# A change to a kernel

A Trainium2 kernel in raw Bass. Each change is traced through the code before it is run; then its result is given, and at the end why.

## The inputs

From the reference program:

~~~python
D_MODEL = 1024
BATCH = 1
SEQ = 512
DEPTH = 2
GLA_HEADS = 4
GLA_DK = 64
GLA_DV = 128
GLA_GATE_RANK = 16
GLA_GATE_TEMP = 16.0
GLA_CHUNK = 64
NSA_HEADS = 8
NSA_KV_GROUPS = 2
NSA_HPG = NSA_HEADS // NSA_KV_GROUPS
NSA_DH = 64
NSA_CMP_BLOCK = 32
NSA_CMP_STRIDE = 16
NSA_CMP_HIDDEN = 128
NSA_SEL_BLOCK = 64
NSA_TOPN = 16
NSA_WINDOW = 512
NSA_QBLOCK = 128
NSA_BRANCHES = 3
SGU_WIDTH = 2 * D_MODEL
SGU_GROUPS = 8
SGU_CHUNK = 128
FFN_HIDDEN = 4 * D_MODEL
NORM_EPS = 1e-6
NEG_BIG = -1e30
POS_BIG = 1e30
EVEN_PROJ_SIZES = (GLA_HEADS * GLA_DK, GLA_HEADS * GLA_DK, GLA_HEADS * GLA_DV, GLA_GATE_RANK, GLA_HEADS * GLA_DV, NSA_HEADS * NSA_DH, NSA_KV_GROUPS * NSA_DH, NSA_KV_GROUPS * NSA_DH, NSA_KV_GROUPS * NSA_DH, NSA_KV_GROUPS * NSA_DH, NSA_KV_GROUPS * NSA_DH, NSA_KV_GROUPS * NSA_DH, NSA_HEADS * NSA_BRANCHES)
EVEN_PROJ_WIDTH = sum(EVEN_PROJ_SIZES)
EVEN_MIX_WIDTH = GLA_HEADS * GLA_DV + NSA_HEADS * NSA_DH
DEPTH_2 = 1
HEAD_DIM = 64
N_HEADS_B = 4
def setup_inputs(seed=0):
    out = dict(first_inputs(seed))
    for name, value in second_inputs(seed + 1).items():
        if name != "x":
            out[name + "_2"] = value
    return out
def setup_inputs(seed=0):
    import zlib
    import numpy as np
    out = dict(_drawn_inputs(seed))
    spreads = {}
    factors = {'nsa_gate_b': 4.701,
     'o_ln_g': 3.8,
     'o_ln_b': 8.0,
     'b_ada_2': 6.216,
     'norm_mix_2': 8.0,
     'norm_ffn_2': 8.0,
     'norm_final_2': 2.781}
    for name, (base, spread) in spreads.items():
        noise = np.random.default_rng([zlib.crc32(name.encode()), seed]).standard_normal(out[name].shape)
        drawn = base * np.exp(spread * noise) if base else spread * noise
        out[name] = jnp.asarray(drawn.astype(out[name].dtype))
    for name, factor in factors.items():
        out[name] = (out[name] * factor).astype(out[name].dtype)
    return out
~~~

## The kernel

This version passes the check below. Parts that the changes do not touch are left out, as marked.

~~~python
from contextlib import ExitStack
import numpy as np
import concourse.bass as bass
from concourse import mybir
F32 = mybir.dt.float32
F32R = mybir.dt.float32r
I32 = mybir.dt.int32
ALU = mybir.AluOpType
ACT = mybir.ActivationFunctionType
AX = mybir.AxisListType
P = 128
SEQ, D = 512, 1024
NT = SEQ // P
DK = D // P
EPS = 1e-6
NEG = -1e30
TILE = 2048
HD = 64
# ... lines 19 to 23 left out
CMP_N, CMP_STRIDE, CMP_BLOCK = 31, 16, 32
# ... lines 25 to 33 left out
        self.engine, self.semaphore, self.n = engine, semaphore, 0
    def link(self, instruction):
        instruction.then_inc(self.semaphore, 1)
        self.n = self.n + 1
        self.engine.wait_ge(self.semaphore, self.n)
    def enter(self, it, links):
        self.base, self.links = self.n, links
# ... lines 41 to 45 left out
        self.first, self.count, self.unit, self.done, self.per = first, count, unit, done, per
E_IN = ("small", "gq", "gk", "gv0", "kc", "gv1", "nq0", "nq1", "ks_kw", "vs_vw", "gr0", "gr1")
# ... lines 48 to 58 left out
    for name, count, units in order:
# ... lines 60 to 64 left out
def program(nc, A, out):
    S, N_TILES, N_UNITS = plan()
    TWO_PIECES = tuple(E_IN.index(name) for name in ("small", "ks_kw", "vs_vw"))
    ctx = ExitStack()
    def loaded(n):
        return 16 * (n // 2 + 1) + 16 * sum(t <= n and t % 2 == n % 2 for t in TWO_PIECES)
# ... lines 71 to 81 left out
    with ctx:
# ... lines 83 to 95 left out
        w_raw = sb("w_raw", [P, 2, TILE])
        w_hi = sb("w_hi", [P, 2, TILE], F32R)
        w_lo = sb("w_lo", [P, 2, TILE], F32R)
# ... lines 99 to 101 left out
        ident = sb("ident", [P, P])
        ones = sb("ones", [P, P])
        causal = sb("causal", [P, P])
        cols = sb("cols", [P, 174])
        col_bias = sb("col_bias", [P, 2, DK])
        col_mod = sb("col_mod", [P, 4, DK])
        small = sb("small", [P, 64])
        ss = sb("ss", [P, 16])
        rstd = sb("rstd", [P, 16])
        root = sb("root", [P, 17])
# ... lines 112 to 115 left out
        col_gain = cols[:, 0:48].rearrange("p (g k) -> p g k", g=6)
# ... lines 117 to 127 left out
        W_, M_, R_, E_, X_, Y_ = 0, 4, 20, 24, 34, 66
        work = place("work", [P, 2, SEQ], W_)
        const_rows = place("const_rows", [P, 3, P], W_)
        m = place("m", [P, NT, D], M_)
        row_gain = place("row_gain", [P, D], R_)
        x_hi = place("x_hi", [P, DK, SEQ], X_, F32R)
        x_lo = place("x_lo", [P, DK, SEQ], X_ + 16, F32R)
# ... lines 135 to 216 left out
        ps = ctx.enter_context(nc.psum_tensor("ps", [P, 8, 512], F32))
        ps_flat = ps[:, :, :].rearrange("p b c -> p (b c)")
        def sem(name):
            return ctx.enter_context(nc.semaphore(name))
        w_loaded = [sem("w_loaded_even"), sem("w_loaded_odd")]
        w_hi_ready, w_lo_ready = sem("w_hi_ready"), sem("w_lo_ready")
        mm_done, bank_free = sem("mm_done"), sem("bank_free")
        acc_free, h2_ready = sem("acc_free"), sem("h2_ready")
        x_loaded, consts_loaded, gains_loaded = [sem(f"x_loaded{t}") for t in range(NT)], sem("consts_loaded"), sem("gains_loaded")
        consts_turned, consts_taken, mod_rows_loaded = sem("consts_turned"), sem("consts_taken"), sem("mod_rows_loaded")
        e_loaded, rows_loaded = sem("e_loaded"), sem("rows_loaded")
        ws_loaded, bs_loaded = sem("ws_loaded"), sem("bs_loaded")
        x_squares = sem("x_squares")
        squares, xs_ready = sem("squares"), sem("xs_ready")
        xt_done, x_hi_ready, x_ready = sem("xt_done"), sem("x_hi_ready"), sem("x_ready")
# ... lines 232 to 259 left out
        ada_rows, ada_spread, ada_mod, c_ready = sem("ada_rows"), sem("ada_spread"), sem("ada_mod"), sem("c_ready")
        ws_summed = sem("ws_summed")
        h_ready, gate_used, y_value, y_hi_ready, cmp_loaded, cmp_x_ready, cmp_back = (sem(x) for x in (
# ... lines 263 to 269 stand in the diff
        w_e, w_eo = rows(A["e_w_in"][0]), rows(A["e_w_out"][0])
        w_f1, w_f2 = [rows(A["ffn_w1"][l]) for l in range(2)], [rows(A["ffn_w2"][l]) for l in range(2)]
        w_o, w_oo = rows(A["o_w_in"][0]), rows(A["o_w_out"][0])
# ... lines 273 to 275 left out
        def by8(t, s):
            return t[:, s, :].rearrange("p (k c) -> p k c", k=8)
# ... lines 278 to 285 left out
        def h2_base(name):
            base = {"f0_0": 0, "f0_1": 12, "f0_2": 24, "f1_0": 32, "f1_1": 44, "f1_2": 56, "g_0": 64, "g_1": 76}
            return base[name]
        HALVED = ("e_out", "f0_down2", "o_out", "f1_down2", "s_out", "g_down1")
        def sum_done(pass_no, t):
            st = S[PASSES[pass_no]]
            if PASSES[pass_no] in HALVED:
                return st.done + st.count - 2 + ((1, 2, 3, 5) if pass_no == 10 else (1, 2, 4, 5))[t]
# ... lines 294 to 300 stand in the diff
            return ps[:, bank_, c:c + 256]
        mixed_after = {6: (0, 1), 7: (2, 3), 8: (4,), 9: (5, 6), 10: (7, 8), 11: (9,), 12: (10, 11), 13: (12, 13),
# ... lines 303 to 307 left out
        ada_column = {0: 0, 1: 1, 3: 2, 4: 3}
        N_UNITS_E = [(it, t, half) for it in range(4) for t in (3, 1, 2, 0) for half in range(2)]
# ... lines 310 to 316 stand in the diff
        lo_parts = {4: (11, 0), 5: (11, 1), 13: (12, 0), 14: (12, 1)}
        def r_during(u):
# ... lines 319 to 367 left out
        def _(sp):
            def load(n, slot, pieces):
                if not isinstance(n, int) or n >= 2:
                    sp.wait_ge(w_lo_ready, n - 1)
                for dst, src in pieces:
                    sp.dma_start(dst, src).then_inc(w_loaded[slot], 16)
# ... lines 374 to 383 left out
            def load_rows(name, w, first_chunk):
                st = S[name]
                def body(i, q, it):
                    s = (st.first + q) % 2
                    load(i + st.first, s, [(by2(w_raw, s), w[:, bass.ds(i * 2 + first_chunk, 2), :])])
                tiles(sp, st, body)
            def load_pairs(name, w, first_block):
                st = S[name]
                with sp.Fori(0, st.count // 2) as it:
                    for q, col in ((0, first_block * P), (1, DFF + first_block * P)):
                        s = (st.first + q) % 2
# ... lines 395 to 402 stand in the diff
                two = {"ks_kw": (KS, KW), "vs_vw": (VS, VW)}
                name, s = E_IN[i], i % 2
                if name == "small":
                    load(i, s, [(by8(w_raw, s)[:, :, P:208], w_e[:, :, GLR + RANK - 80:GLR + RANK]),
                                (by8(w_raw, s)[:, :, 208:256], w_e[:, :, NG + NG_COLS - 48:NG + NG_COLS])])
                elif name in two:
                    load(i, s, [(by8(w_raw, s)[:, :, q * P:(q + 1) * P], w_e[:, :, c:c + P])
# ... lines 410 to 418 stand in the diff
            row_load(24, 1, 48, A["b_ada_2"][0].rearrange("(k p) -> k p", p=P))
            row_load(72, 1, 16, A["o_ln_g"][0].rearrange("(k p) -> k p", p=P))
            row_load(0, 2, 16, A["o_ln_b"][0].rearrange("(k p) -> k p", p=P))
# ... lines 422 to 428 stand in the diff
                             A["nsa_cmp_w1"][0, x].rearrange("(a q) h -> q a h", q=P)).then_inc(cmp_loaded, 16)
            for i in range(4, len(E_IN)):
                load_e(i)
            for i, chunk in enumerate(E_OUT):
                n = S["e_out"].first + i
                load(n, n % 2, [(by2(w_raw, n % 2), w_eo[:, 2 * chunk:2 * chunk + 2, :])])
            sp.wait_ge(n_taken, N_N // 2)
            row(A["norm_g"][0, 1])
            load_cols("f0_up0", w_f1[0], 0)
            def mlp_loads(l, rows_before, h_before, src):
                load_rows(f"f{l}_down0", w_f2[l], 0)
                sp.wait_ge(h_ready, h_before)
# ... lines 441 to 450 left out
            sp.wait_ge(h_ready, 8)
# ... lines 452 to 455 left out
            sp.wait_ge(y_ready, 16)
# ... lines 457 to 474 left out
            for t in range(3):
                sp.wait_ge(final_done, t + 1)
                sp.dma_start(out[0, t * P:(t + 1) * P, :], m[:, t, :]).then_inc(stored, 16)
            sp.wait_ge(last_second, 1)
            sp.dma_start(out[0, 3 * P:4 * P, D // 2:D], m[:, 3, D // 2:D]).then_inc(stored, 16)
            sp.wait_ge(stored, 16 * 5)
        @block.gpsimd
        def _(pool):
            chain = Chain(pool, pool_chain)
            nc.gpsimd.memset(ident[:, :], 0.0).then_inc(pool_chain, 1)
# ... lines 485 to 491 left out
            chain.link(nc.gpsimd.affine_select(out=ident[:, :], in_=ident[:, :], compare_op=ALU.not_equal, fill=1.0,
                                               base=0, pattern=[[-1, P]], channel_multiplier=1))
            chain.link(nc.gpsimd.affine_select(out=causal[:, :], in_=causal[:, :], compare_op=ALU.is_ge, fill=NEG,
                                               base=0, pattern=[[-1, P]], channel_multiplier=1))
            nc.gpsimd.memset(small[:, 22:23], EPS)
            nc.gpsimd.memset(ones[:, :], 1.0).then_inc(consts_made, 1)
            chain.link(nc.gpsimd.affine_select(out=gla_mask[:, :], in_=gla_mask[:, :], compare_op=ALU.is_ge, fill=0.0,
                                               base=0, pattern=[[1, P]], channel_multiplier=-1))
            chain.link(nc.gpsimd.affine_select(out=gla_mask[:, CH:P], in_=gla_mask[:, CH:P], compare_op=ALU.is_ge,
                                               fill=0.0, base=-CH, pattern=[[0, CH]], channel_multiplier=1))
            nc.gpsimd.memset(am[:, :, :, :], 0.0)
            nc.gpsimd.memset(cmp_hid[:, :, :], 0.0)
            nc.gpsimd.memset(small[:, 21:22], 4.0 * EPS)
# ... lines 505 to 510 stand in the diff
                                            base=P * t - (CMP_BLOCK - 1), pattern=[[-CMP_STRIDE, 32]],
                                            channel_multiplier=1)
# ... lines 513 to 571 left out
            nc.gpsimd.iota(col_no[:, 0:256], pattern=[[1, 256]], base=0, channel_multiplier=0).then_inc(f_made, 1)
            nc.gpsimd.iota(col_no[:, 256:257], pattern=[[0, 1]], base=0, channel_multiplier=1).then_inc(f_made, 1)
# ... lines 574 to 578 left out
        def _(act):
            chain = Chain(act, act_chain)
            def split_hi(n, slot, arrived, used):
                act.wait_ge(w_loaded[slot], arrived)
                if not isinstance(used, int) or used > 0:
                    act.wait_ge(mm_done, used)
                nc.scalar.activation(w_hi[:, slot, :], w_raw[:, slot, :], ACT.Copy).then_inc(w_hi_ready, 1)
# ... lines 586 to 609 left out
            def square_m(t, e, src, dst):
                c = e % 16
                return nc.scalar.activation(dst, src, ACT.Square, scale=1.0 / 32.0, accum_out=ss[:, c:c + 1])
            def root_of(t, e, src, dst):
                c = e % 16
                chain.link(square_m(t, e, src, dst))
                nc.scalar.activation(root[:, c:c + 1], ss[:, c:c + 1], ACT.Sqrt, bias=small[:, 22:23]).then_inc(squares, 1)
            def root_table():
# ... lines 618 to 627 stand in the diff
                    act.wait_ge(xt_done, x_base(p, a) + (3, 4, 3, 4, 7, 8, 7, 8)[k])
                    if k in (2, 3, 6, 7) or (k >= 2 and p >= 4):
                        act.wait_ge(x_ready, x_base(p, a) + k - 1)
                    if p >= 4 and k % 2:
                        nc.scalar.activation(dst, src, ACT.Identity, scale=gain,
                                             bias=col_bias[:, p - 4, k:k + 1]).then_inc(x_hi_ready, 1)
                    elif p >= 4:
                        value = work[:, k // 2 % 2, 0:256]
                        chain.link(nc.scalar.activation(value, src, ACT.Identity, scale=gain, bias=col_bias[:, p - 4, k:k + 1]))
                        nc.scalar.activation(dst, value, ACT.Copy).then_inc(x_hi_ready, 1)
                    else:
                        nc.scalar.activation(dst, src, ACT.Copy, scale=gain).then_inc(x_hi_ready, 1)
# ... lines 640 to 643 left out
            def post(pass_no, e, partial, h_before, p):
# ... lines 645 to 657 left out
                def head_split_hi(i):
                    act.wait_ge(w_loaded[(n + i) % 2], loaded(n + i))
                    nc.scalar.activation(head_hi[p, i][:, :], w_raw[:, (n + i) % 2, :], ACT.Copy).then_inc(w_hi_ready, 1)
# ... lines 661 to 676 left out
                if p < 5:
                    split_hi(n + 2, n % 2, loaded(n + 2), st.done + st.count + 1)
# ... lines 679 to 682 left out
            def cload(dst, src, s=consts_loaded):
                act.dma_start(dst, src, allow_slow_non_contiguous=True).then_inc(s, 16)
            cload(const_rows[0:32, 0, :], A["norm_g"].rearrange("l (f two) (k p) -> two (l f) k p", two=2, p=P)[0], gains_loaded)
            act.wait_ge(consts_made, 1)
            root_table()
# ... lines 688 to 708 stand in the diff
            N_E = 3
            cload(b_forget[:, :], A["b_forget_2"][0].rearrange("(k o) -> k o", o=1), mod_rows_loaded)
            def take_in(x):
                i, f = e_unit(x)
                name, bank_ = E_IN[i], x % 3
                src = ps[:, bank_, :]
                act.wait_ge(mm_done, x + 1)
                if name == "small" and f == 0:
                    o = nc.scalar.activation(f_row[HD:P, :], src[HD:P, :], ACT.Copy)
                elif name == "small":
# ... lines 719 to 732 left out
                elif name in ("nq0", "nq1"):
                    for z in range(2):
                        r = slice(z * HD, (z + 1) * HD)
                        nc.scalar.activation(nq_s[r, 4 * (name == "nq1") + 2 * f + z, :], ps[r, bank_, :], ACT.Copy,
                                             scale=HD ** -0.5).then_inc(heads_hi, 1)
                    return
                elif name == "ks_kw":
                    if f == 0:
                        act.wait_ge(gla_mm, 2)
                    for g in range(2):
                        r, other = slice(g * HD, (g + 1) * HD), slice((1 - g) * HD, (2 - g) * HD)
                        nc.scalar.activation(key_hi[f][g][r, :], ps[r, bank_, :], ACT.Copy).then_inc(heads_hi, 1)
                        nc.scalar.activation(key_hi[f][g][other, :], ps[r, bank_, :], ACT.Copy).then_inc(heads_hi, 1)
# ... lines 746 to 752 left out
            def gate_logs():
                act.wait_ge(consts_taken, 3)
# ... lines 755 to 759 left out
                for b_ in range(2):
                    nc.scalar.activation(t1[:, b_, :], t1[:, b_, :], ACT.Ln, bias=1.0).then_inc(gla_pre, 1)
# ... lines 762 to 793 left out
            def ahead_of(x):
# ... lines 795 to 798 left out
                if x == 18:
                    act.wait_ge(gn_mm, 1)
                    nc.scalar.activation(gn_sum[:, :], ps[:, 4, :], ACT.Sqrt, scale=4.0 / P,
                                         bias=small[:, 21:22]).then_inc(gn_ms, 1)
# ... lines 803 to 862 left out
            def n_exp(u, z):
# ... lines 864 to 868 left out
                nc.scalar.activation(n_prob[:, u % 2, z, 0:nk], ps[:, 2 * (u % 2) + z, 0:nk], ACT.Exp, scale=-1.0,
                                     bias=n_stat(u)[:, z:z + 1], accum_out=n_stat(u)[:, 2 + z:3 + z]).then_inc(n_exped, 1)
# ... lines 871 to 1048 left out
            def take_filled(j):
# ... lines 1050 to 1059 left out
                elif name == "s_qkb":
                    nc.scalar.activation(q_kb[:, 2 * i + f, :], src, ACT.Copy,
                                         scale=HD ** -0.5 if i == 0 else 1.0).then_inc(bank_free, 1)
# ... lines 1063 to 1110 left out
            for part in range(2):
                st, base, up_base = S[f"g_up{part}"], h2_base(f"g_{part}"), 12 * part
                def turn(i, q, it, st=st, base=base, up_base=up_base, ahead=False):
                    if not ahead:
                        split_next(st, i, q, it)
                    for f in range(2):
                        if q == 0:
                            unit_wait(st, i, f)
                            act.wait_ge(h2_ready, it * 2 + (base + f + 1))
# ... lines 1120 to 1141 left out
            nc.scalar.activation(m[:, 2, :], m[:, 2, :], ACT.Copy, scale=rstd[:, 10:11]).then_inc(final_done, 1)
            first, second = slice(0, D // 2), slice(D // 2, D)
# ... lines 1144 to 1148 left out
            nc.scalar.activation(root[:, 11:12], ss[:, 12:13], ACT.Sqrt, bias=ss[:, 11:12]).then_inc(squares, 1)
            act.wait_ge(tail_gained, 2)
            act.wait_ge(tail_rstd, 2)
            nc.scalar.activation(m[:, 3, first], m[:, 3, first], ACT.Copy, scale=rstd[:, 11:12]).then_inc(last_first, 1)
# ... lines 1153 to 1155 left out
        def _(dve):
            chain = Chain(dve, dve_chain)
            def split_lo(n, slot):
                dve.wait_ge(w_hi_ready, n + 1)
                nc.vector.tensor_tensor(w_lo[:, slot, :], w_raw[:, slot, :], w_hi[:, slot, :].bitcast(F32),
                                        ALU.subtract).then_inc(w_lo_ready, 1)
# ... lines 1162 to 1171 left out
            def rooted(e):
                c = e % 16
                dve.wait_ge(squares, e + 1)
                chain.link(nc.vector.reciprocal(rstd[:, c:c + 1], root[:, c:c + 1]))
            def normed(t, e):
# ... lines 1177 to 1187 stand in the diff
                    dve.wait_ge(x_hi_ready, x_base(p, a) + k + 1)
                    if p >= 4 and k % 2:
                        rest = work[:, k // 2 % 2, 256:512]
                        chain.link(nc.vector.scalar_tensor_tensor(rest, turned_piece(p, a, k), col_gain[:, p, k:k + 1],
                                                                  hi.bitcast(F32), ALU.mult, ALU.subtract))
                        o = nc.vector.tensor_scalar(dst, rest, col_bias[:, p - 4, k:k + 1], None, ALU.add)
                    elif p >= 4:
                        o = nc.vector.tensor_tensor(dst, work[:, k // 2 % 2, 0:256], hi.bitcast(F32), ALU.subtract)
# ... lines 1196 to 1198 left out
                    o.then_inc(x_ready, 1)
            def head_split_lo(p, i):
                n = S[HEADS[p]].first + i
                dve.wait_ge(w_hi_ready, n + 1)
                nc.vector.tensor_tensor(head_lo[p, i][:, :], w_raw[:, n % 2, :], head_hi[p, i][:, :].bitcast(F32),
                                        ALU.subtract).then_inc(w_lo_ready, 1)
            def split_counted(n):
                dve.wait_ge(w_lo_ready, n)
                split_lo(n, n % 2)
# ... lines 1208 to 1211 left out
            def post(pass_no, e, partial, row_no, p):
                n = S[HEADS[p]].first
                dve.wait_ge(rows_loaded, 16 * row_no)
                def gained(t):
                    dve.wait_ge(squares, e + 2 * (t // 2) + t + 1)
# ... lines 1217 to 1239 left out
                normed(2, e + 6)
                normed(3, e + 7)
                turned_lo(p, 1)
                dve.wait_ge(w_lo_ready, n + 2)
                split_lo(n + 2, n % 2)
            def add_sum(pass_no, t):
                dve.wait_ge(mm_done, sum_done(pass_no, t))
# ... lines 1247 to 1274 stand in the diff
                    dve.wait_ge(gla_pre, b_ + 1)
                    chain.link(nc.vector.tensor_scalar(cum[:, b_, :], cum[:, b_, :], 0.0, None, ALU.min))
                    chain.link(nc.vector.tensor_tensor(cum[:, b_, :], cum[:, b_, :], t1[:, b_, :], ALU.subtract))
# ... lines 1278 to 1281 left out
                    nc.vector.tensor_tensor(k_end[:, b_, :].rearrange("p (n c) -> p n c", c=CH),
                                            c3[:, :, CH - 1:CH].broadcast_to([P, 8, CH]), c3,
                                            ALU.subtract).then_inc(gla_log, 1)
# ... lines 1285 to 1316 left out
            def cmp_max(w):
# ... lines 1318 to 1327 left out
                nc.vector.tensor_tensor(flat, flat, stat.unsqueeze(2).broadcast_to([P, 16, 32]),
                                        ALU.subtract).then_inc(cmp_less, 1)
# ... lines 1330 to 1349 left out
            def heads_low(x):
                bank_ = x % 3
# ... lines 1352 to 1358 left out
            def keys_low(x):
                bank_, f = x % 3, x - 16
                for g in range(2):
                    r, other = slice(g * HD, (g + 1) * HD), slice((1 - g) * HD, (2 - g) * HD)
                    dve.wait_ge(heads_hi, 8 + 4 * f + 2 * g + 2)
                    for dst in (r, other):
                        o = nc.vector.tensor_tensor(key_lo[f][g][dst, :], ps[r, bank_, :],
                                                    key_hi[f][g][r, :].bitcast(F32), ALU.subtract)
                o.then_inc(bank_free, 1)
# ... lines 1368 to 1376 stand in the diff
                if x == 5:
                    nc.vector.memset(state[:, :, 0, :], 0.0)
# ... lines 1379 to 1399 left out
                if x == 17:
# ... lines 1401 to 1403 left out
                    nc.vector.reciprocal(gn_sum[:, :], gn_sum[:, :]).then_inc(gn_rs, 1)
# ... lines 1405 to 1435 left out
            def n_take(pair):
                it, t, half = N_UNITS_E[2 * pair]
                toks = slice(t * P, (t + 1) * P)
# ... lines 1439 to 1441 left out
                nc.vector.tensor_tensor(lo, src, hi.bitcast(F32), ALU.subtract).then_inc(n_taken, 1)
# ... lines 1443 to 1449 left out
            def gla_part(hd):
                dve.wait_ge(gla_hi_ready, hd + 1)
                nc.vector.tensor_tensor(gla_lo[:, hd, :], o_gla[:, hd, :], gla_hi[:, hd, :].bitcast(F32),
                                        ALU.subtract).then_inc(gla_ready, 1)
            def split_lo_part(n, part):
                dve.wait_ge(w_hi_ready, n + 1)
                c = slice(part * TILE // 2, (part + 1) * TILE // 2)
                o = nc.vector.tensor_tensor(w_lo[:, n % 2, c], w_raw[:, n % 2, c], w_hi[:, n % 2, c].bitcast(F32), ALU.subtract)
                if part:
                    o.then_inc(w_lo_ready, 1)
# ... lines 1460 to 1489 left out
            def mlp_up(l, part):
                st = S[f"f{l}_up{part}"]
                columns = ada_taken_at.get((l, part), {})
                for i in range(st.count):
                    if part or i > 1:
                        split_next(st, i, i)
                    for f in range(2):
# ... lines 1497 to 1499 left out
                        blk = slice(i * 2 + f, i * 2 + f + 1)
# ... lines 1501 to 1748 left out
            def mg_part(f):
                dve.wait_ge(y_hi_ready, 16 + f + 1)
                nc.vector.tensor_tensor(mg_lo[:, f, :], gate_of(f), mg_hi[:, f, :].bitcast(F32),
                                        ALU.subtract).then_inc(mg_ready, 1)
# ... lines 1753 to 1775 left out
            def swiglu_pair(st, part, it, ahead):
                for q in range(2):
# ... lines 1778 to 1781 left out
                    for f in range(2):
                        blk, w_ = bass.ds(it * 2 + f, 1), work[:, f:f + 1, :]
# ... lines 1784 to 1788 left out
                        two_parts(h2_hi[:, blk, :], h2_lo[:, blk, :], w_).then_inc(h2_ready, 1)
# ... lines 1790 to 1810 left out
            def ended(t, cols, done):
# ... lines 1812 to 1814 left out
                nc.vector.tensor_tensor(h[:, t, cols], h[:, t, cols], m[:, t, cols], ALU.add).then_inc(h_ready, 1)
# ... lines 1816 to 1828 left out
            def rooted_for_act(e):
                c = e % 16
                dve.wait_ge(squares, e + 1)
                nc.vector.reciprocal(rstd[:, c:c + 1], root[:, c:c + 1]).then_inc(tail_rstd, 1)
# ... lines 1833 to 1841 left out
            nc.vector.tensor_scalar(m[:, 3, halves[1]], m[:, 3, halves[1]], rstd[:, 11:12], None,
                                    ALU.mult).then_inc(last_second, 1)
        @block.tensor
        def _(pe):
            def mm3(dst, a_hi, a_lo, b_hi, b_lo, start, stop_):
                nc.tensor.matmul(dst, a_hi, b_hi, start=start, stop=False)
                nc.tensor.matmul(dst, a_hi, b_lo, start=False, stop=False)
# ... lines 1849 to 1867 stand in the diff
                    c = (t % 2) * P
                    o = nc.tensor.transpose(turned_piece(p, t // 2, k)[:, c:c + P], m[:, t, k * P:(k + 1) * P], ident[:, :])
                    if t % 2:
                        o.then_inc(xt_done, 1)
            def head_tile(p, st, i, a, first, between=None):
                n, toks, base = st.first + i, slice(256 * a, 256 * a + 256), x_base(p, a)
                hi, lo = head_by8(head_hi, p, i), head_by8(head_lo, p, i)
                pe.wait_ge(w_hi_ready, n + 1)
                if first:
                    if a == 0:
                        pe.wait_ge(bank_free, st.unit + 2 * i + 2)
                    pe.wait_ge(w_lo_ready, n + 1)
                    begun = 0 if a else 3
                    for k, f in ([(k, f) for f in range(2) for k in range(begun)] +
                                 [(k, f) for k in range(begun, DK) for f in range(2)]):
                        pe.wait_ge(x_ready, base + max(k + 1, begun + f if begun else 1))
# ... lines 1884 to 1889 left out
                for f in range(2):
                    dst, blk = ps[:, (st.unit + 2 * i + f) % 4, toks], slice(f * P, (f + 1) * P)
# ... lines 1892 to 1898 left out
                pe.wait_ge(w_lo_ready, n + 1)
                for f in range(2):
                    dst, blk = ps[:, (st.unit + 2 * i + f) % 4, toks], slice(f * P, (f + 1) * P)
# ... lines 1902 to 1905 left out
            def turned_tile(st, i, source=None, q=None, after=None):
                s = (st.first + (i if q is None else q)) % 2
                pe.wait_ge(w_lo_ready, i + (st.first + 1))
                hi, lo = by8(w_hi, s), by8(w_lo, s)
                for f in range(2):
                    b_ = (st.unit + 2 * (i if q is None else q) + f) % 4
                    pe.wait_ge(bank_free, i * 2 + (st.unit + f + 1))
                    blk = slice(f * P, (f + 1) * P)
                    for k in range(DK):
                        if source is not None and f == 0:
                            pe.wait_ge(x_ready, DK * source + k + 1)
# ... lines 1917 to 1928 left out
            def straight_tile(st, i, q):
                s = (st.first + q) % 2
                pe.wait_ge(w_lo_ready, i + (st.first + 1))
                hi, lo = by8(w_hi, s), by8(w_lo, s)
                for t in range(NT):
# ... lines 1934 to 1936 left out
                    for k in range(DK):
                        toks = slice(t * P, (t + 1) * P)
# ... lines 1939 to 1942 left out
            def wide_tile(st, i):
                s, (j, part) = (st.first + i) % 2, divmod(i, 2)
                pe.wait_ge(w_lo_ready, st.first + i + 1)
                hi, lo = by4(w_hi, s), by4(w_lo, s)
                for t in range(NT):
                    toks = slice(t * P, (t + 1) * P)
# ... lines 1949 to 1992 left out
            def summed(name, pass_no, a_hi, a_lo, ready=None, base=0, by_token=False, before=None, order=(2, 3, 0, 1)):
                st = S[name]
                def part(i, t):
                    pe.wait_ge(w_lo_ready, st.first + i + 1)
                    last = pass_no == 10 and (i, t) == (st.count - 1, NT - 1)
                    if ready is not None:
                        pe.wait_ge(ready, i * 2 + (base + 2))
                    s, toks = (st.first + i) % 2, slice(t * P, (t + 1) * P)
                    hi, lo = by2(w_hi, s), by2(w_lo, s)
                    for half in range(2):
                        for kk in range(2):
                            k, cols = i * 2 + kk, slice(half * 512, half * 512 + 512)
# ... lines 2005 to 2026 left out
            pe.wait_ge(consts_made, 1)
            warm(8)
# ... lines 2029 to 2036 stand in the diff
                    nc.tensor.transpose(ps[:, 2 + which, 0:count], const_rows[0:count, which, :],
                                        ident[0:count, 0:count]).then_inc(consts_turned, 1)
# ... lines 2039 to 2047 stand in the diff
                if name == "small" and f == 1:
                    pe.wait_ge(bank_free, 4 + 1)
                    for t in range(NT):
                        o = nc.tensor.transpose(ps[:, bank_, t * 32:(t + 1) * 32], f_row[96:128, t * P:(t + 1) * P],
                                                ident[96:128, 96:128])
                elif name in ("gv0", "gv1", "vs_vw"):
                    for t in (2 * f, 2 * f + 1):
                        for k in range(DK):
                            toks = slice(t * P, (t + 1) * P)
                            o = mm3(ps[:, bank_, (t % 2) * 256:(t % 2) * 256 + 256], x_hi[:, k, toks], x_lo[:, k, toks],
                                    hi[:, k, :], lo[:, k, :], k == 0, k == DK - 1)
# ... lines 2059 to 2083 stand in the diff
                for b_ in range(2):
                    nc.tensor.matmul(ps[:, 6 + b_, :], w_gate[HD:HD + RANK, b_ * P:(b_ + 1) * P], f_row[HD:HD + RANK, :],
                                     start=True, stop=True).then_inc(gla_mm, 1)
# ... lines 2087 to 2099 left out
            def cmp_turn_back():
                pe.wait_ge(cmp_act, 1)
                n = HD + 2 * CMP_N
                nc.tensor.transpose(ps[:, 7, 320:320 + n], cmp_rows[0:n, :], ident[0:n, 0:n]).then_inc(cmp_back, 1)
# ... lines 2104 to 2137 left out
            def scores_gla(v):
                b_, t = divmod(v, 4)
                toks = slice(t * P, (t + 1) * P)
# ... lines 2141 to 2146 left out
            def turn_gla(v):
                b_, t = divmod(v, 4)
                toks = slice(t * P, (t + 1) * P)
                nc.tensor.transpose(ps[:, 3, P:2 * P], k_end[:, b_, toks], ident[:, :]).then_inc(gla_a, 1)
# ... lines 2151 to 2188 left out
            def gn_spreads():
                pe.wait_ge(gn_rs, 1)
                for hd in range(GLA_HEADS):
                    r = slice(32 * hd, 32 * hd + 32)
                    nc.tensor.matmul(ps[:, 3 + hd, :], ident[r, 32 * hd:32 * hd + 1].broadcast_to([32, P]), gn_sum[r, :],
                                     start=True, stop=True).then_inc(gn_spread, 1)
            def in_the_middle(x):
                if x == 15:
# ... lines 2197 to 2204 stand in the diff
                    gate_scores()
                if 8 <= x < 16:
                    ds_gla(x - 8)
# ... lines 2208 to 2229 left out
            def n_scores(u):
                it, t, half = N_UNITS_E[u]
                hd, g, nk, toks = 2 * it + half, it // 2, P * (t + 1), slice(t * P, (t + 1) * P)
# ... lines 2233 to 2268 left out
            def fill_r(x, k):
                i, f = divmod(x, 2)
                if k == 0:
                    pe.wait_ge(w_lo_ready, i + 1)
# ... lines 2273 to 2275 left out
                hi, lo, blk = by8(w_hi, i % 2), by8(w_lo, i % 2), slice(f * P, (f + 1) * P)
# ... lines 2277 to 2285 left out
            def e_part(i, t):
                st = S["e_out"]
                pe.wait_ge(w_lo_ready, st.first + i + 1)
                s, toks = (st.first + i) % 2, slice(t * P, (t + 1) * P)
                hi, lo = by2(w_hi, s), by2(w_lo, s)
                src_hi, src_lo = (gla_hi, gla_lo) if E_OUT[i] < 2 else (nsa_hi, nsa_lo)
                for half in range(2):
                    for kk in range(2):
                        k, cols_ = (2 * E_OUT[i] + kk) % 4, slice(half * 512, half * 512 + 512)
# ... lines 2295 to 2368 left out
            def far_unit(x):
# ... lines 2370 to 2374 left out
                hi, lo, blk = by8(w_hi, s), by8(w_lo, s), slice(f * P, (f + 1) * P)
# ... lines 2376 to 2391 left out
            def s_scores(u):
                s = u % 2
                dil_, it, t, half = S_UNITS[u]
                r, toks = slice(half * HD, (half + 1) * HD), slice(t * P, (t + 1) * P)
# ... lines 2396 to 2590 left out
~~~

## The check

Each version is built for the chip and then run in the instruction-level simulator with its race detector on. The run must end, and the outputs must be finite and agree with the reference within bounds. A version can fail by a data race, a semaphore race, a deadlock, NaN or inf, wrong values, a read of memory that it has not written, or a refusal by the build. The simulator fills memory that was never written with NaN and refuses most reads of bytes that still belong to an earlier tile. The race detector takes semaphore waits and drains, with what follows from them, as order. Queue order serves between TensorE's matmuls and transposes, except in the row-tile case below; on another engine it does not order a compute instruction's write after an earlier compute instruction's read, whatever the distance. It also counts as data races, when nothing orders them, two engines on one PSUM bank and 32-partition quadrant, reads included; two matmuls from different row tiles of one tiling mode into one bank and quadrant; and two Pool instructions in which different Q7 cores both read or both write the same 16 partitions, the cores being counted from each operand's start partition. A wait on an engine's compute instruction covers its earlier compute instructions. Most reads of SBUF or PSUM bytes last written under another tensor's name are refused, padding included.

## Change 1, to the kernel above

~~~diff
--- before.py
+++ after.py
@@ -263,7 +263,7 @@
             "h_ready", "gate_used", "y_value", "y_hi_ready", "cmp_loaded", "cmp_x_ready", "cmp_back"))
         final_done, stored = sem("final_done"), sem("stored")
         tail_gained, tail_rstd = sem("tail_gained"), sem("tail_rstd")
-        x2_rooted, x2_scaled = sem("x2_rooted"), sem("x2_scaled")
+        x1_half, w1_hi_half, w1_lo_half = sem("x1_half"), sem("w1_hi_half"), sem("w1_lo_half")
         last_first, last_second = sem("last_first"), sem("last_second")
         def rows(w):
             return w.rearrange("(k p) c -> p k c", p=P)
@@ -294,7 +294,9 @@
             return st.done + st.count - 1 + t + 1
         HEADS = {1: "f0_up0", 2: "o_u0", 3: "f1_up0", 4: "s_qk", 5: "g_up0"}
         def x_base(p, a):
-            return DK + 2 * DK * (p - 1) + DK * a
+            return 2 * DK * p + DK * a
+        def first_piece(k):
+            return ps[:, 4 + k // 2, (k % 2) * 256:(k % 2) * 256 + 256]
         def turned_piece(p, a, k):
             bank_ = 4 * a + (S[HEADS[p]].unit + (0, 1, 0, 1, 2, 3, 2, 3)[k]) % 4
             c = (0, 0, 1, 1, 0, 0, 1, 1)[k] * 256
@@ -310,7 +312,7 @@
         N_N = len(N_UNITS_E)
         DENSE_E = 2 * E_IN.index("gr0")
         def e_unit(x):
-            return {1: (1, 0), 2: (0, 1)}.get(x, divmod(x, 2))
+            return {1: (1, 0), 2: (1, 1), 3: (0, 1)}.get(x, divmod(x, 2))
         r_first = {DENSE_E + 1: 2, DENSE_E + 2: 12, DENSE_E + 3: 22}
         E_OUT = (2, 0, 1, 3)
         hi_parts = {2: (11, 0), 3: (11, 1), 11: (12, 0), 12: (12, 1)}
@@ -395,8 +397,10 @@
                         load(it * 2 + (st.first + q), s, [(by8(w_raw, s), w[:, :, bass.ds(it * 256 + col, 256)])])
             def row(src):
                 sp.dma_start(row_gain[:, :], src.partition_broadcast(P)).then_inc(rows_loaded, 16)
-            for t in range(NT):
+            def load_x(t):
                 sp.dma_start(h[:, t, :], A["x"][0, t * P:(t + 1) * P, :]).then_inc(x_loaded[t], 16)
+            def row_load(first, which, count, src):
+                sp.dma_start(const_rows[first:first + count, which, :], src, allow_slow_non_contiguous=True).then_inc(consts_loaded, 16)
             def load_e(i):
                 first = {"gq": GQ, "gk": GK, "gv0": GV, "gv1": GV + 256, "kc": KC, "nq0": NQ, "nq1": NQ + 256,
                          "gr0": GR, "gr1": GR + 256}
@@ -410,9 +414,12 @@
                                 for q, c in enumerate(two[name])])
                 else:
                     load(i, s, [(by8(w_raw, s), w_e[:, :, first[name]:first[name] + 256])])
-            def row_load(first, which, count, src):
-                sp.dma_start(const_rows[first:first + count, which, :], src, allow_slow_non_contiguous=True).then_inc(consts_loaded, 16)
+            load_x(0)
+            load_x(1)
             load_e(0)
+            load_e(1)
+            load_x(2)
+            load_x(3)
             row_load(0, 1, 8, A["norm_mix_2"][0].rearrange("(k p) -> k p", p=P))
             row_load(8, 1, 8, A["norm_ffn_2"][0].rearrange("(k p) -> k p", p=P))
             row_load(16, 1, 8, A["c_2"][0].rearrange("(k p) -> k p", p=P))
@@ -422,7 +429,7 @@
             row_load(16, 2, 2, A["gla_b_gate"][0].rearrange("(k p) -> k p", p=P))
             row_load(18, 2, 4, A["gla_norm"][0])
             row_load(22, 2, 32, A["nsa_cmp_pos"][0].rearrange("x (a b) d -> (x a) (b d)", b=2))
-            for i in range(1, 4):
+            for i in range(2, 4):
                 load_e(i)
             for x in range(2):
                 sp.dma_start(cmp_w1[x][:, :, :],
@@ -505,6 +512,9 @@
             pool.wait_ge(w_hi_ready, 1)
             used = [by8(w_, 0)[:, :, P:2 * P] for w_ in (w_lo, w_raw, w_hi)]
             nc.gpsimd.tensor_tensor(used[0], used[1], used[2].bitcast(F32), ALU.subtract).then_inc(w_lo_ready, 1)
+            pool.wait_ge(w_hi_ready, 2)
+            second = [by8(w_, 1)[:, :, P:2 * P] for w_ in (w_lo, w_raw, w_hi)]
+            nc.gpsimd.tensor_tensor(second[0], second[1], second[2].bitcast(F32), ALU.subtract).then_inc(w_lo_ready, 1)
             for t in range(NT):
                 for tile_, fill in ((cmp_add, NEG), (cmp_one, 0.0)):
                     nc.gpsimd.affine_select(out=tile_[:, t, :], in_=tile_[:, t, :], compare_op=ALU.is_ge, fill=fill,
@@ -618,10 +628,13 @@
                 nc.scalar.activation(root[:, 16:17], small[:, 22:23], ACT.Sqrt)
             def bank_pair(t):
                 return ps_flat[:, t * 1024:(t + 1) * 1024]
-            def first_hi():
+            def first_hi(a):
                 for k in range(DK):
-                    act.wait_ge(xt_done, k + 1)
-                    nc.scalar.activation(x_hi[:, k, :], ps[:, k, :], ACT.Copy, scale=col_gain[:, 0, k:k + 1]).then_inc(x_hi_ready, 1)
+                    act.wait_ge(xt_done, x_base(0, a) + k + 1)
+                    nc.scalar.activation(x_hi[:, k, 256 * a:256 * a + 256], first_piece(k), ACT.Copy,
+                                         scale=col_gain[:, 0, k:k + 1]).then_inc(x_hi_ready, 1)
+            def sqrt_of(t, bias):
+                nc.scalar.activation(root[:, t:t + 1], ss[:, t:t + 1], ACT.Sqrt, bias=bias).then_inc(squares, 1)
             def turned_hi(p, a):
                 for k in range(DK):
                     src, dst, gain = turned_piece(p, a, k), x_hi[:, k, 256 * a:256 * a + 256], col_gain[:, p, k:k + 1]
@@ -688,21 +701,22 @@
             act.wait_ge(x_loaded[0], 16)
             nc.scalar.activation(small[:, 0:1], h[:, 0, 0:1], ACT.Copy).then_inc(bank_free, 4)
             root_of(0, 0, h[:, 0, :], m[:, 0, :])
+            act.wait_ge(x_loaded[1], 16)
+            chain.link(square_m(1, 1, h[:, 1, 0:D // 2], m[:, 1, 0:D // 2]))
             act.wait_ge(x_squares, 1)
-            nc.scalar.activation(root[:, 1:2], ss[:, 1:2], ACT.Sqrt, bias=small[:, 22:23]).then_inc(squares, 1)
-            act.wait_ge(x_loaded[2], 16)
-            root_of(2, 2, h[:, 2, :], m[:, 2, :])
-            act.wait_ge(x_loaded[3], 16)
-            chain.link(square_m(3, 3, h[:, 3, 0:D // 2], m[:, 3, 0:D // 2]))
-            act.wait_ge(x_squares, 2)
-            nc.scalar.activation(root[:, 3:4], ss[:, 3:4], ACT.Sqrt, bias=ss[:, 15:16]).then_inc(squares, 1)
-            act.wait_ge(x2_rooted, 1)
-            nc.scalar.activation(m[:, 2, :], h[:, 2, :], ACT.Copy, scale=rstd[:, 2:3]).then_inc(x2_scaled, 1)
+            sqrt_of(1, ss[:, 15:16])
             act.wait_ge(w_loaded[0], loaded(0))
             nc.scalar.activation(by8(w_hi, 0)[:, :, P:2 * P], by8(w_raw, 0)[:, :, P:2 * P], ACT.Copy).then_inc(w_hi_ready, 1)
             act.wait_ge(consts_taken, 1)
-            first_hi()
-            split_hi(1, 1, loaded(1), 0)
+            first_hi(0)
+            act.wait_ge(w_loaded[1], loaded(1))
+            nc.scalar.activation(by8(w_hi, 1)[:, :, 0:P], by8(w_raw, 1)[:, :, 0:P], ACT.Copy).then_inc(w1_hi_half, 1)
+            nc.scalar.activation(by8(w_hi, 1)[:, :, P:2 * P], by8(w_raw, 1)[:, :, P:2 * P], ACT.Copy).then_inc(w_hi_ready, 1)
+            act.wait_ge(x_squares, 2)
+            sqrt_of(2, small[:, 22:23])
+            act.wait_ge(x_loaded[3], 16)
+            root_of(3, 3, h[:, 3, :], m[:, 3, :])
+            first_hi(1)
             cload(w_gate[HD:HD + RANK, :], A["gla_w_gate"][0], e_loaded)
             cload(gate_rows[:, :], A["nsa_gate_b"][0].partition_broadcast(P), e_loaded)
             cload(cmp_w2[:, :, :], A["nsa_cmp_w2"][0].rearrange("x h d -> h x d"), e_loaded)
@@ -1177,11 +1191,12 @@
                 c = e % 16
                 rooted(e)
                 nc.vector.tensor_scalar(m[:, t, :], h[:, t, :], rstd[:, c:c + 1], None, ALU.mult).then_inc(xs_ready, 1)
-            def first_lo():
+            def first_lo(a):
                 for k in range(DK):
-                    dve.wait_ge(x_hi_ready, k + 1)
-                    nc.vector.scalar_tensor_tensor(x_lo[:, k, :], ps[:, k, :], col_gain[:, 0, k:k + 1],
-                                                   x_hi[:, k, :].bitcast(F32), ALU.mult, ALU.subtract).then_inc(x_ready, 1)
+                    toks = slice(256 * a, 256 * a + 256)
+                    dve.wait_ge(x_hi_ready, x_base(0, a) + k + 1)
+                    nc.vector.scalar_tensor_tensor(x_lo[:, k, toks], first_piece(k), col_gain[:, 0, k:k + 1],
+                                                   x_hi[:, k, toks].bitcast(F32), ALU.mult, ALU.subtract).then_inc(x_ready, 1)
             def turned_lo(p, a):
                 for k in range(DK):
                     hi, dst = x_hi[:, k, 256 * a:256 * a + 256], x_lo[:, k, 256 * a:256 * a + 256]
@@ -1247,28 +1262,29 @@
                 nc.vector.tensor_tensor(m[:, t, :], m[:, t, :], bank_pair(t), ALU.add).then_inc(m_added, 1)
             nc.vector.memset(small[:, 16:17], 0.0).then_inc(h2_ready, 2)
             nc.vector.memset(small[:, 17:18], 0.0).then_inc(gate_used, 2)
-            def square_x(t, cols, start, c):
+            def square_x(t, cols, base, c):
                 dve.wait_ge(x_loaded[t], 16)
                 nc.vector.tensor_tensor_reduce(out=m[:, t, cols], in0=h[:, t, cols], in1=h[:, t, cols], scale=1.0 / D,
-                                               scalar=start, op0=ALU.mult, op1=ALU.add,
+                                               scalar=base, op0=ALU.mult, op1=ALU.add,
                                                accum_out=ss[:, c:c + 1]).then_inc(x_squares, 1)
-            square_x(1, slice(0, D), 0.0, 1)
+            square_x(1, slice(D // 2, D), EPS, 15)
             dve.wait_ge(consts_turned, 1)
             nc.vector.tensor_copy(cols[:, 0:32], ps[:, 0, 0:32]).then_inc(consts_taken, 1)
             normed(0, 0)
-            square_x(3, slice(D // 2, D), EPS, 15)
-            dve.wait_ge(squares, 3)
-            nc.vector.reciprocal(rstd[:, 2:3], root[:, 2:3]).then_inc(x2_rooted, 1)
-            normed(1, 1)
-            rooted(3)
-            for half in range(2):
-                cols_ = slice(half * D // 2, (half + 1) * D // 2)
-                nc.vector.tensor_scalar(m[:, 3, cols_], h[:, 3, cols_], rstd[:, 3:4], None, ALU.mult).then_inc(xs_ready, 1)
-            first_lo()
+            rooted(1)
+            nc.vector.tensor_scalar(m[:, 1, 0:D // 2], h[:, 1, 0:D // 2], rstd[:, 1:2], None, ALU.mult).then_inc(x1_half, 1)
+            nc.vector.tensor_scalar(m[:, 1, D // 2:D], h[:, 1, D // 2:D], rstd[:, 1:2], None, ALU.mult).then_inc(xs_ready, 1)
+            first_lo(0)
+            square_x(2, slice(0, D), 0.0, 2)
+            dve.wait_ge(w1_hi_half, 1)
+            nc.vector.tensor_tensor(by8(w_lo, 1)[:, :, 0:P], by8(w_raw, 1)[:, :, 0:P], by8(w_hi, 1)[:, :, 0:P].bitcast(F32),
+                                    ALU.subtract).then_inc(w1_lo_half, 1)
+            normed(2, 2)
+            normed(3, 3)
+            first_lo(1)
             for which, (first, count) in ((1, (32, 88)), (2, (120, 54))):
                 dve.wait_ge(consts_turned, which + 1)
                 nc.vector.tensor_copy(cols[:, first:first + count], ps[:, 2 + which, 0:count]).then_inc(consts_taken, 1)
-            split_counted(1)
             def gate_sums():
                 dve.wait_ge(e_masks, 1)
                 for b_ in range(2):
@@ -1368,9 +1384,9 @@
             def in_between(x):
                 if x == 2:
                     gate_sums()
-                if x == 3:
+                if x == 4:
                     dve.wait_ge(e_loaded, 16 * 3)
-                    dve.wait_ge(bank_free, 4 + 3)
+                    dve.wait_ge(bank_free, 4 + 4)
                     nc.vector.tensor_tensor(branch_gate[:, :, :], branch_gate[:, :, :],
                                             gate_rows[:, :].unsqueeze(1).broadcast_to([P, NT, NG_COLS]),
                                             ALU.add).then_inc(gates_added, 1)
@@ -1849,19 +1865,21 @@
                 return nc.tensor.matmul(dst, a_lo, b_hi, start=False, stop=stop_)
             def warm(count):
                 for _ in range(count):
-                    nc.tensor.matmul(ps[:, 7, 3 * P:4 * P], ones[:, :], ident[:, :], start=True, stop=True)
-            def first_transposes():
-                for t in range(NT):
-                    if t == 2:
-                        pe.wait_ge(x2_scaled, 1)
-                    else:
-                        pe.wait_ge(xs_ready, min(t, 2) + 1)
-                    for k in range(DK):
-                        if t == NT - 1 and k == DK // 2:
-                            pe.wait_ge(xs_ready, 4)
-                        o = nc.tensor.transpose(ps[:, k, t * P:(t + 1) * P], m[:, t, k * P:(k + 1) * P], ident[:, :])
-                        if t == NT - 1:
-                            o.then_inc(xt_done, 1)
+                    nc.tensor.matmul(ps[:, 3, 3 * P:4 * P], ones[:, :], ident[:, :], start=True, stop=True)
+            def first_transposed(t):
+                if t == 1:
+                    pe.wait_ge(x1_half, 1)
+                else:
+                    pe.wait_ge(xs_ready, t + 1)
+                if t == 2:
+                    pe.wait_ge(x_ready, DK)
+                for k in range(DK):
+                    if t == 1 and k == DK // 2:
+                        pe.wait_ge(xs_ready, 2)
+                    c = (t % 2) * P
+                    o = nc.tensor.transpose(first_piece(k)[:, c:c + P], m[:, t, k * P:(k + 1) * P], ident[:, :])
+                    if t % 2:
+                        o.then_inc(xt_done, 1)
             def transposed(p, t):
                 pe.wait_ge(xs_ready, 4 * p + t + 1)
                 for k in range(DK):
@@ -2029,8 +2047,8 @@
             pe.wait_ge(gains_loaded, 16)
             nc.tensor.transpose(ps[:, 0, 0:32], const_rows[0:32, 0, :], ident[0:32, 0:32]).then_inc(consts_turned, 1)
             warm(4)
-            pe.wait_ge(consts_taken, 1)
-            first_transposes()
+            first_transposed(0)
+            first_transposed(1)
             def later_consts():
                 pe.wait_ge(consts_loaded, 16 * 9)
                 for which, count in ((1, 88), (2, 54)):
@@ -2039,9 +2057,7 @@
             def dense(x, middle):
                 i, f = e_unit(x)
                 name, s, bank_ = E_IN[i], i % 2, x % 3
-                if f == 0 and x < 2:
-                    pe.wait_ge(w_hi_ready, i + 1)
-                elif f == 0:
+                if f == 0:
                     pe.wait_ge(w_lo_ready, i + 1)
                 pe.wait_ge(bank_free, x + 2)
                 hi, lo = by8(w_hi, s), by8(w_lo, s)
@@ -2059,25 +2075,28 @@
                         if t % 2 == 0:
                             middle(x)
                 else:
-                    blk = slice(f * P, (f + 1) * P) if name != "small" else slice(P, 2 * P)
-                    behind = {0: 3, 1: DK}.get(x)
-                    for k in range(DK + behind if x < 2 else 0):
-                        if k < DK:
-                            if x == 0:
-                                pe.wait_ge(x_ready, k + 1)
-                            nc.tensor.matmul(ps[:, bank_, :], hi[:, k, blk], x_hi[:, k, :], start=(k == 0), stop=False)
-                            nc.tensor.matmul(ps[:, bank_, :], hi[:, k, blk], x_lo[:, k, :], start=False, stop=False)
-                        if k == behind:
-                            pe.wait_ge(w_lo_ready, i + 1)
-                        if k >= behind:
-                            kk = k - behind
-                            o = nc.tensor.matmul(ps[:, bank_, :], lo[:, kk, blk], x_hi[:, kk, :], start=False, stop=(kk == DK - 1))
-                    for k in range(DK if x >= 2 else 0):
+                    blk = slice(f * P, (f + 1) * P)
+                    for k in range(DK):
                         o = mm3(ps[:, bank_, :], hi[:, k, blk], lo[:, k, blk], x_hi[:, k, :], x_lo[:, k, :],
                                 k == 0, k == DK - 1)
                         if k == 3:
                             middle(x)
                 o.then_inc(mm_done, 1)
+            def first_unit(x, a):
+                i, f = e_unit(x)
+                toks, base = slice(256 * a, 256 * a + 256), x_base(0, a)
+                hi, lo = by8(w_hi, i), by8(w_lo, i)
+                blk = slice(f * P, (f + 1) * P) if x else slice(P, 2 * P)
+                pe.wait_ge(*((w_hi_ready, 1), (w1_hi_half, 1), (w_hi_ready, 2))[x])
+                for k in range(DK):
+                    pe.wait_ge(x_ready, base + k + 1)
+                    nc.tensor.matmul(ps[:, x, toks], hi[:, k, blk], x_hi[:, k, toks], start=(k == 0), stop=False)
+                    nc.tensor.matmul(ps[:, x, toks], hi[:, k, blk], x_lo[:, k, toks], start=False, stop=False)
+                pe.wait_ge(*((w_lo_ready, 1), (w1_lo_half, 1), (w_lo_ready, 2))[x])
+                for k in range(DK):
+                    o = nc.tensor.matmul(ps[:, x, toks], lo[:, k, blk], x_hi[:, k, toks], start=False, stop=(k == DK - 1))
+                if a:
+                    o.then_inc(mm_done, 1)
             def gate_scores():
                 pe.wait_ge(e_loaded, 16 * 3)
                 pe.wait_ge(bank_free, 4 + 1)
@@ -2197,8 +2216,16 @@
                     cmp_scores(0)
                 if x == 16:
                     cmp_products(1)
+            first_unit(0, 0)
+            first_unit(1, 0)
+            first_transposed(2)
+            first_transposed(3)
+            first_unit(2, 0)
             for x in range(DENSE_E):
-                dense(x, in_the_middle)
+                if x < 3:
+                    first_unit(x, 1)
+                else:
+                    dense(x, in_the_middle)
                 if x == 0:
                     later_consts()
                 if x == 1:
~~~

### Trace

1. The hunks, in order.
   - Semaphores: `x2_rooted`, `x2_scaled` go; `x1_half`, `w1_hi_half`, `w1_lo_half` come.
   - `x_base(p, a)` becomes `2 * DK * p + DK * a`; new `first_piece(k)` is a 256-column half of PSUM bank `4 + k // 2`.
   - `e_unit`: units 1, 2, 3 become (1,0), (1,1), (0,1).
   - sp: `load_x` and `row_load` are moved; order is x0, x1, e0, e1, x2, x3, the rows, then e2 and e3.
   - Pool: a second half-tile subtract into `w_lo` slot 1, on `w_hi_ready`, `w_lo_ready`.
   - ACT: `first_hi(a)` on `first_piece`; `sqrt_of`; a new start-up order over `ss`, `root`, `m`, `w_hi` slot 1.
   - DVE: `first_lo(a)`; a new start-up order; `split_counted(1)` goes; `in_between` trigger 3 becomes 4.
   - PE: `warm` moves from bank 7 to bank 3; `first_transposed(t)` replaces `first_transposes`; `first_unit(x, a)` takes units 0 to 2 in two token halves; `dense` loses its special cases.

2. `x_base`: old value for p=1, a=0 was 8 + 0 = 8; the new value is 16. Pass 0 now makes two halves of 8 increments each on `xt_done`, `x_hi_ready` and `x_ready`, where before it made 8 in all. So pass 1 begins after 16, and the counts agree.

3. x statistics. `squares` on ACT runs `root_of(0)`=1, `sqrt_of(1)`=2, `sqrt_of(2)`=3, `root_of(3)`=4. `normed(0,0)`, `rooted(1)`, `normed(2,2)`, `normed(3,3)` wait for 1, 2, 3, 4.
   `x_squares` reaches 1 after `square_x(1, slice(D // 2, D), EPS, 15)`, and ACT waits for it before `sqrt_of(1, ss[:, 15:16])`. The first-half sum in `ss[:, 1:2]` is linked by `chain.link`. EPS is counted once. `x_squares` 2 covers tile 2, whose bias is `small[:, 22:23]`. These close.

4. Could start-up deadlock? DVE runs `normed(0,0)` (`xs_ready` 1), `x1_half` 1, `xs_ready` 2, then `first_lo(0)`, which needs `x_hi_ready` 1 to 8 from `first_hi(0)`, which needs `xt_done` 1 to 8 from PE on tile 1. PE there needs only `x1_half` and `xs_ready` 2, already given.
   Next PE runs `first_unit(0, 0)` (`w_hi_ready` 1, `x_ready` 1 to 8, `w_lo_ready` 1 from Pool) and `first_unit(1, 0)` (`w1_hi_half`, then `w1_lo_half`). DVE gives the latter after `square_x(2, ...)`, which needs x tile 2 only. PE then takes `xs_ready` 3 and 4. ACT's `sqrt_of(2)` needs `x_squares` 2, given by DVE before its `w1_hi_half` wait. No cycle.

5. PSUM, banks 4 to 7. `first_piece(k)` is `ps[:, 4 + k // 2, (k % 2) * 256: ...]`: k=0 and 1 lie in bank 4, k=2 and 3 in bank 5, k=4 and 5 in bank 6, k=6 and 7 in bank 7. The old layout gave each k a bank of its own (`ps[:, k, ...]`).
   First trip, tile 1 on PE: transpose k=0 writes bank 4 columns 128 to 255 and increments `xt_done` to 1; transpose k=1 then writes bank 4 columns 384 to 511 and increments it to 2.
   ACT, k=0: `act.wait_ge(xt_done, x_base(0, a) + k + 1)` waits for 1, then reads bank 4 columns 0 to 255. Is PE's transpose k=1 held away from that read? Between the two transposes PE has only the `xs_ready` wait at `k == DK // 2`, which is k=4. ACT's wait of 1 does not cover the increment to 2. So PE writes bank 4 while ACT may read it, in every quadrant, with no ordering either way.
   Middle trip, k=4: ACT waits for 5, while transpose k=5 writes the same bank 6. Last pair: ACT at k=6 waits for 7 and transpose k=7 writes bank 7. Second half: counts 9 to 16, the same pattern.

6. ACT against DVE on the same banks. After ACT's k=0 increments `x_hi_ready` to 1, DVE's `first_lo(0)` passes `dve.wait_ge(x_hi_ready, x_base(0, a) + k + 1)` and reads `first_piece(0)` in bank 4. ACT's k=1 waits for `xt_done` 2 only, then reads `first_piece(1)`, also bank 4. Nothing makes ACT wait for `x_ready` 1. This is a second unordered pair on one bank and quadrant. The check counts reads, and the Trainium skill's PSUM page says that VectorE-read with ScalarE-read on one bank and quadrant collides, disjoint columns included.
   The sister routine shows the need: `turned_hi` waits for `(3, 4, 3, 4, 7, 8, 7, 8)[k]` transposes, past the last one needed in the shared bank, and for `x_ready` at k in `(2, 3, 6, 7)`. `first_hi` has neither.

7. Does some other wait order step 5 by accident? ACT's last wait before `first_hi(0)` is `consts_taken` 1, which comes from DVE's copy of bank 0, ahead of `normed(0, 0)` on DVE; it says nothing of tile 1's transposes. The `w_loaded[0]` wait is a DMA's. Nothing covers transpose k=1.

8. Reuse of banks 4 to 7 by tile 2: `pe.wait_ge(x_ready, DK)` is all eight DVE reads, each behind its ACT read. That closes. The removed `consts_taken` wait on PE: bank 0 is next written by `first_unit(0, 0)`, after `x_ready` 1, which DVE gives after its copy of bank 0. That closes too.

9. `later_consts` writes banks 3 and 4 after `first_unit(0, 1)`, which waits for `x_ready` 16, so `first_lo(1)` is over. `warm` in bank 3 is PE as well, in queue order. `first_unit` halves: the a=1 `start=True` clears the bank's bits, but the a=0 group is complete and its data is kept. These close.

10. Weights. Pool increments `w_lo_ready` for tile 0, then for tile 1 after `w_hi_ready` 2, in order. The slot 1 lower half has DVE's `w1_lo_half`; PE waits for it in unit 1, and the upper half by `w_lo_ready` 2 in unit 2. Load of tile 3 into slot 1 waits for `w_lo_ready` 2, and DVE's own read of `w_raw` slot 1 is not covered by that count directly. Most of Pool's path to 2 runs through ACT's second half-split, not DVE, so an overwrite there is possible on paper; the load of tile 3 is a further suspicion and weaker than step 5.

11. `in_between`: unit 3 is now (0,1), so the gate rows appear one unit later, and `bank_free` 4 + 4 with trigger 4 agrees.

12. Weighing. No operand that the build would refuse was seen, and no cycle. Steps 5 and 6 stand on printed lines and are met in the very first pieces, on any schedule, since they concern missing order and not timing. Step 10 comes later. The forecast is a data race: PE writing bank 4 for k=1 of tile 1 against ACT reading bank 4 for k=0, with ACT against DVE on the same bank right behind it.

Verdict before the run: it fails with a data race (chance of passing: 3 in 100).

### Result

The version failed with a data race.

~~~text
PsumBankConflict: PSUM bank conflict (core 0): Activation READ(ps) and the earlier PE WRITE(ps) both use PSUM bank 4, partitions 0-31, and nothing orders them: the earlier instruction is PE instruction #23 and engine Activation is only synchronized with PE instructions through #22.
Prior Instruction I-6156 :  PE Matmult out=[dt.float32@ps_set+2432:[[4096, 128], [1, 128]]] in=[dt.float32@ident_set:[[128, 128], [1, 128]], dt.float32@m_set+1152:[[4096, 128], [1, 128]]] start_tensor_calc=True stop_tensor_calc=True is_transpose=True tile_size=(128, 128) tile_position=(0, 0)  update:S[xt_done]++1
Current Instruction I-1250 : ACT Activation wait:S[xt_done]>=1 out=[dt.float32r@x_hi_set:[[4096, 128], [1, 256]]] in=[dt.float32@ps_set+2048:[[4096, 128], [1, 256]], 0, dt.float32@cols_set:[[174, 128], [1, 1]], 0] func=ActivationFunctionType.Copy  update:S[x_hi_ready]++1
~~~

## Trying a fix

Step 5 found it: the ACT read at `ps_set+2048` is `first_piece(0)`, and instruction #23 at +2432 is tile 1's transpose k=1, both in bank 4; `xt_done>=1` covers #22 only. Step 10's `w_raw` overwrite also needs closing, by ordering `w_lo_ready` 2 behind `w1_lo_half`.

~~~diff
--- before.py
+++ after.py
@@ -297,5 +297,6 @@
             return 2 * DK * p + DK * a
         def first_piece(k):
-            return ps[:, 4 + k // 2, (k % 2) * 256:(k % 2) * 256 + 256]
+            c = (0, 0, 1, 1, 0, 0, 1, 1)[k] * 256
+            return ps[:, 4 + (0, 1, 0, 1, 2, 3, 2, 3)[k], c:c + 256]
         def turned_piece(p, a, k):
             bank_ = 4 * a + (S[HEADS[p]].unit + (0, 1, 0, 1, 2, 3, 2, 3)[k]) % 4
@@ -514,4 +515,5 @@
             nc.gpsimd.tensor_tensor(used[0], used[1], used[2].bitcast(F32), ALU.subtract).then_inc(w_lo_ready, 1)
             pool.wait_ge(w_hi_ready, 2)
+            pool.wait_ge(w1_lo_half, 1)
             second = [by8(w_, 1)[:, :, P:2 * P] for w_ in (w_lo, w_raw, w_hi)]
             nc.gpsimd.tensor_tensor(second[0], second[1], second[2].bitcast(F32), ALU.subtract).then_inc(w_lo_ready, 1)
@@ -631,5 +633,7 @@
             def first_hi(a):
                 for k in range(DK):
-                    act.wait_ge(xt_done, x_base(0, a) + k + 1)
+                    act.wait_ge(xt_done, x_base(0, a) + (3, 4, 3, 4, 7, 8, 7, 8)[k])
+                    if k in (2, 3, 6, 7):
+                        act.wait_ge(x_ready, x_base(0, a) + k - 1)
                     nc.scalar.activation(x_hi[:, k, 256 * a:256 * a + 256], first_piece(k), ACT.Copy,
                                          scale=col_gain[:, 0, k:k + 1]).then_inc(x_hi_ready, 1)
~~~

Neighbouring pieces now lie in different banks. ACT reads a bank after its last transpose, and its second piece after DVE has read the first. `w_lo_ready` 2 now follows DVE's read of `w_raw`, so the load of tile 3 is ordered too. DVE reaches `w1_lo_half` without Pool's second subtract, so no cycle appears. The remaining risk is in left-out waits that may assume eight `x_ready` increments in pass 0 or the old unit order. Chance of passing: 77 in 100.

The patched version passed the check.

The patched version passed, so the two bank-order hunks and the Pool wait hold together; it was not run on a chip. The patch cures the reported fault with real order. The Pool wait was not tested alone, so the run does not prove that it was needed. It makes Pool's upper-half subtract wait for DVE's lower-half one. The forecast's risk in left-out waits was a guess, and no fault came of it.

## Why change 1 failed

The rule is the check's own: two engines on one PSUM bank and quadrant must be ordered, reads included, so disjoint columns do not help. Before the change each k had its own bank, `ps[:, k, ...]`, and `xt_done` rose only for the last tile.

A chip would be harmed whenever the two overlap: the Trainium skill's PSUM page reports `PSUM_COLLISION` and mostly wrong data for a ScalarE read against a TensorE write.

The trace in hindsight. Step 5 decided it, and it holds.

The message does not name step 6's pair, ACT against DVE on one bank; in the patched version the new piece order and the `x_ready` wait close it. Nor does it name step 10's overwrite, which the code bears out more firmly than the step put it: `load(3, ...)` waits for `w_lo_ready` 2, and nothing printed put DVE's read of `w_raw` slot 1 before that count. The patched version adds `pool.wait_ge(w1_lo_half, 1)`. No run showed either of these two by itself.

The failing run settles step 5 only. The pass of the patched version agrees with steps 4, 8 and 9, but singles none of them out.

To carry over. When a change packs pieces that had a PSUM bank each into one bank, check that every access by one engine to a quadrant of that bank is ordered, before or after, against every access by another engine there, reads against reads and disjoint columns included.
